# A change to a kernel

A Trainium2 kernel in raw Bass for eight cores. Each change is traced through the code before it is run; then its result is given, and at the end why.

## The inputs

From the reference program:

~~~python
D_MODEL = 1024
BATCH = 8
SEQ = 2048
DEPTH = 1
DEC_BATCH = 128
DEC_SEQ = 1
PAST_LEN = 16384
PAGE_SIZE = 128
D_CONV = D_MODEL
CONV_WIDTH = 31
D_POOL = D_MODEL
POOL_WINDOWS = (2, 4, 8, 16)
POOL_GROUPS = len(POOL_WINDOWS)
POOL_GW = D_POOL // POOL_GROUPS
POOL_MAX = 16
D_FF = ((8 * D_MODEL // 3 + 127) // 128) * 128
N_MOD = 9
D_IN = 2 * D_CONV + D_POOL + 2 * D_MODEL
DN_ALPHA = (2.0 * DEPTH) ** 0.25
DN_BETA = (8.0 * DEPTH) ** -0.25
FFN_RES = 0.5
LN_EPS = 1e-5
kernel_name = "gated_conv_pool_macaron_decoder_step"
def setup_inputs(seed: int = 0) -> dict:
    key = jax.random.key(seed)
    ks = jax.random.split(key, 32)
    f32 = jnp.float32
    def nrm(k, shape, scale):
        return jax.random.normal(k, shape, f32) * scale
    def gain(k, shape):
        return 1.0 + 0.05 * jax.random.normal(k, shape, f32)
    L = DEPTH
    return {
        "x_prompt": nrm(ks[0], (BATCH, SEQ, D_MODEL), 1.0),
        "x_sample": nrm(ks[1], (DEC_BATCH, DEC_SEQ, D_MODEL), 1.0),
        "state_conv": nrm(ks[2], (L, DEC_BATCH, CONV_WIDTH - 1, D_CONV), 0.5),
        "state_pool": nrm(ks[3], (L, DEC_BATCH, POOL_MAX - 1, D_POOL), 1.0),
        "c_prompt": nrm(ks[4], (BATCH, D_MODEL), 1.0),
        "c_sample": nrm(ks[5], (DEC_BATCH, D_MODEL), 1.0),
        "w_ada": nrm(ks[6], (L, D_MODEL, N_MOD * D_MODEL), 0.5 * D_MODEL ** -0.5),
        "b_ada": nrm(ks[7], (L, N_MOD * D_MODEL), 0.01),
        "ffn1_w_in": nrm(ks[8], (L, D_MODEL, 2 * D_FF), D_MODEL ** -0.5),
        "ffn1_w_out": nrm(ks[9], (L, D_FF, D_MODEL), DN_BETA * D_FF ** -0.5),
        "ln1_g": gain(ks[10], (L, D_MODEL)),
        "ln1_b": nrm(ks[11], (L, D_MODEL), 0.02),
        "w_in": nrm(ks[12], (L, D_MODEL, D_IN), D_MODEL ** -0.5),
        "conv_w": nrm(ks[13], (L, CONV_WIDTH, D_CONV), CONV_WIDTH ** -0.5),
        "conv_b": nrm(ks[14], (L, D_CONV), 0.02),
        "conv_ln_g": gain(ks[15], (L, D_CONV)),
        "conv_ln_b": nrm(ks[16], (L, D_CONV), 0.02),
        "w_conv_out": nrm(ks[17], (L, D_CONV, D_MODEL), D_CONV ** -0.5),
        "pool_w": nrm(ks[18], (L, POOL_GROUPS, POOL_GW, POOL_GW), POOL_GW ** -0.5),
        "pool_scale": 1.0 + 0.1 * jax.random.normal(ks[19], (L, D_POOL), f32),
        "w_pool_out": nrm(ks[20], (L, D_POOL, D_MODEL), D_POOL ** -0.5),
        "w_out": nrm(ks[21], (L, D_MODEL, D_MODEL), DN_BETA * D_MODEL ** -0.5),
        "ln2_g": gain(ks[22], (L, D_MODEL)),
        "ln2_b": nrm(ks[23], (L, D_MODEL), 0.02),
        "ffn2_w_in": nrm(ks[24], (L, D_MODEL, 2 * D_FF), D_MODEL ** -0.5),
        "ffn2_w_out": nrm(ks[25], (L, D_FF, D_MODEL), DN_BETA * D_FF ** -0.5),
        "ln3_g": gain(ks[26], (L, D_MODEL)),
        "ln3_b": nrm(ks[27], (L, D_MODEL), 0.02),
    }
~~~

## The kernel

This version passes the check below. Parts that the changes do not touch are left out, as marked.

~~~python
import numpy as np
from contextlib import ExitStack
import concourse.bass as bass
import concourse.mybir as mybir
from concourse.bass_utils import run_bass_kernel_spmd
F32 = mybir.dt.float32
BF16 = mybir.dt.bfloat16
AF = mybir.ActivationFunctionType
ALU = mybir.AluOpType
AX = mybir.AxisListType
D = 1024
KC = 8
DFF = 2816
FC = 22
NP = 1024
SW = 16
# ... lines 17 to 23 left out
NM = 256
# ... lines 25 to 29 left out
NTOEP = 7
# ... lines 31 to 38 left out
        self.tiles = [(c, nb) for c in range(0, w, nb)]
        self.nt = len(self.tiles)
        self.s = w > NP
GA = Grp("a", 1044, 348)
GB = Grp("b", 1024, 512)
# ... lines 44 to 50 left out
    def mark(self, *keys, step=1):
        self.n += step
        for k in keys:
            self.at[k] = self.n
        return self.sem, step
    def wait_ge(self, e, key):
        v = self.known.get(key, 0) if not self.known else self.known[key]
        if self.met.get(id(e), 0) < v:
            self.met[id(e)] = v
            e.wait_ge(self.sem, v)
# ... lines 61 to 63 left out
def emit(tables):
# ... lines 65 to 93 left out
    y_d = {"a": dout("y_a", [KC, 128, NP + SW]), "b": dout("y_b", [KC, 128, NP])}
# ... lines 95 to 105 left out
    with es:
        def sb(name, shape, dt=F32):
            return es.enter_context(nc.sbuf_tensor(name, list(shape), dt))
        ones_bf = sb("ones_bf", [128, 128], BF16)
# ... lines 110 to 122 left out
        VB = sb("VB", [128, KC * GA.W])
        VS = sb("VS", [128, NG * (GHAL + NM)], BF16)
# ... lines 125 to 127 left out
        mean_sb = sb("mean_sb", [128, GA.W])
        rstd_sb = sb("rstd_sb", [128, GA.W])
# ... lines 130 to 141 left out
        ps = es.enter_context(nc.psum_tensor("ps", [128, 8, 512], F32))
# ... lines 143 to 150 left out
        tst = VS[:, 0:7 * 1152].rearrange("p (s n) -> p s n", n=1152)
        conv = VB[:, 0:8192].rearrange("p (g n) -> p g n", n=NM)
# ... lines 153 to 156 left out
        XV = VB[:, :].rearrange("p (c n) -> p c n", n=GA.W)
        hpre = R[:, 14616:14616 + 8352].rearrange("p (c n) -> p c n", n=GA.W)
        shb = cin[:, :, :].rearrange("p c t -> p (c t)").bitcast(BF16)[:, 0:KC * 17].rearrange("p (c t) -> p c t", t=17)
        pre = [XS[:, i, :] for i in range(3)] + [mean_sb[:, :], rstd_sb[:, :]] + [
            R[:, 8352 + 2088 * i:8352 + 2088 * i + 2088].bitcast(F32) for i in range(3)]
        s1, s2 = mean_sb[:, 0:512], rstd_sb[:, 0:512]
        cms, crs = mean_sb[:, 512:512 + NM], rstd_sb[:, 512:512 + NM]
        rflat = ring[:, :, :].rearrange("p s n -> p (s n)")
        hflat = h_t["a"][:, :, :].rearrange("p c n -> p (c n)")
        tsqv = VS[:, 2816:2816 + KC * 192].rearrange("p (c n) -> p c n", n=192)
        kn = lambda a, n: a.rearrange("p (k n) -> p k n", n=n)
        mslot = [poolw[:, :, :, :].rearrange("p a b n -> p (a b n)").bitcast(F32), mean_sb[:, 0:NP], rstd_sb[:, 0:NP]]
# ... lines 169 to 177 left out
        class Quad:
            def __init__(self, g, hh, tbufs, other, xb, yb, cb):
# ... lines 180 to 182 left out
                self.hh, self.xb, self.yb, self.cb = hh, xb, yb, cb
                H, W = self.H, 2 * self.H
                self.W = W
                self.b11, self.b12 = hh[:, 0:4, 0:H], hh[:, 0:4, H:W]
                self.b21, self.b22 = hh[:, 4:8, 0:H], hh[:, 4:8, H:W]
                self.t1, self.t2, self.t4 = [kn(a[:, 0:4 * H], H) for a in tbufs]
                self.t3 = self.b12
                self.first = other[:, 6:8, :].rearrange("p c n -> p (c n)").bitcast(F32)
            def bank(self, banks):
                return ps[:, banks[0]:banks[0] + self.nh, 0:self.w]
# ... lines 193 to 197 left out
        Q1 = Quad(GB, h_t["b"], [xs_bf[:, 4176:6224], xs_bf[:, 0:2048], xs_bf[:, 2048:4096]], h_t["a"], ([0], [1]), [2], [3])
        QA = Quad(GA, h_t["a"], thirds(xs_bf), h_t["b"], ([0, 1], [2, 3]), [6, 7], [4, 5])
        QB = Quad(GB, h_t["b"], thirds(VS), h_t["a"], ([0], [1]), [2], [3])
        def wblock(v):
            return v[:, 0:4, 0:256], v[:, 4:8, 0:256], v[:, 0:4, 256:512], v[:, 4:8, 256:512]
        def chunk(base, g, c):
            return base[:, c * g.W:(c + 1) * g.W]
        def hp(c):
            return hpre[:, c, :]
        def pb(b, g):
            return ps[:, 3 * b:3 * b + g.nt, 0:g.NB]
        def pbs(b):
            return ps[:, 3 * b + 2, 328:344]
        def P3(ap, g):
            return ap.rearrange("p (t n) -> p t n", n=g.NB)
        def bank(b, g):
            return [(ps[:, 3 * b + i, 0:n], c0, n) for i, (c0, n) in enumerate(g.tiles)]
# ... lines 215 to 218 left out
        def pv(name, c):
            i = PV[name] * 8 + c
            return pT[:, i:i + 1]
        def pooled(g, c):
            return pool3[:, c * g.W:(c + 1) * g.W]
        def lnsum(g, i, r0, n):
            hh = h_t[g.name]
            return hh[:, 2 + 2 * i:4 + 2 * i, :].rearrange("p c n -> p (c n)").bitcast(F32)[:, r0:r0 + n]
        def m1_of(g, oc):
            return R[:, 8352 + oc * 2088:8352 + oc * 2088 + 2 * g.W].bitcast(F32) if oc < 5 else chunk(VB, g, oc)
        def pieces(b, g, c0, c1):
            out = []
            while c0 < c1:
                t, o = divmod(c0, g.NB)
                n = min(c1 - c0, g.NB - o)
                out.append((ps[:, 3 * b + t, o:o + n], c0, n))
                c0 += n
# ... lines 236 to 239 left out
        def fold_dst(n):
            return mean_sb[:, 0:1024].bitcast(BF16)[:, (n % 4) * 512:(n % 4) * 512 + 512]
# ... lines 242 to 244 left out
                  ("mb", "b", 5): 16, ("mb", "a", 1): 17}
        def paced(st, u):
            return u < 2 or u % 2 == 0 or st != "f2a" and u == FC - 1
        MID_FOLDS = [(), (), (0,), (3,), (6,), (9,), (12,), (15,)]
        FOLDS = [(), (), (1, 2), (4, 5), (7, 8), (10, 11), (13, 14), ()]
        GATE = {2: 0.5 / ALPHA, 5: 0.5 / ALPHA, 8: 0.5 / ALPHA}
# ... lines 251 to 256 stand in the diff
        def signal(name):
            if name not in signals:
                signals[name] = Signal(es.enter_context(nc.semaphore(name)), tables.get(name, {}))
            return signals[name]
        P = signal("pe_acc")
        A = signal("act_out")
        V = signal("dve_out")
        def DM(name):
            return signal("d_" + name)
# ... lines 266 to 280 left out
        def mod_wait(e, *ms):
            for m, c in ms:
                V.wait_ge(e, ("mod", (8 * m + c) // 4))
        class Steps:
            def __init__(self):
                self.gens = []
            def add(self, g):
                self.gens.append(g)
            def step(self, n=1):
                for _ in range(n):
                    while self.gens:
                        try:
                            next(self.gens[0])
                            break
                        except StopIteration:
                            self.gens.pop(0)
            def drain(self):
                while self.gens:
                    self.step()
        def tensor_program(e):
            bg = Steps()
            held = {}
            def take(banks, sig, key):
                for b in banks:
                    if b in held:
                        held[b][0].wait_ge(e, held[b][1])
                    held[b] = (sig, key)
            def take_group(b, g, sig, key):
                take(range(3 * b, 3 * b + g.nt), sig, key)
            def mmk(outs, lt, rt, k, nk):
                ins = None
                for o, c0, n in outs:
                    ins = e.matmul(o, lt, rt[:, c0:c0 + n], start=(k == 0), stop=(k == nk - 1))
                return ins
            def ada(i, w=None, direct=None):
                key = ("ada", i)
                if direct is None:
# ... lines 318 to 323 left out
                A.wait_ge(e, "cT")
                bk = 6 + i % 2
                take([bk], V, ("mod", i))
                ins = None
                for m in range(4):
                    for k in range(KC):
# ... lines 330 to 344 stand in the diff
                yield
                for k in range(KC + 2):
                    yield
            def early(j, i0, i1):
                key = ("f1a", j // 2)
                v = wv(key, KC, 512)
                for b in range(2):
# ... lines 352 to 354 left out
                    ins = None
                    for k in range(i0, i1):
# ... lines 357 to 359 left out
                        ins = mmk(bank(b, GA), v[:, k, o:o + 128], hp(k), k, KC)
                    if i1 == KC:
                        ins.then_inc(*P.mark(("early", j, b)))
            def shift_bias():
                take([6], V, "shift1")
                for j in range(4):
                    key = ("f1a", j // 2)
                    v = wv(key, KC, 512)
                    for b in range(2):
# ... lines 369 to 371 left out
                        for k in range(KC):
                            ins = e.matmul(ps[:, 6, i * 17:(i + 1) * 17], v[:, k, o:o + 128], shb[:, k, :],
                                           start=(k == 0), stop=(k == KC - 1))
                    if j % 2:
                        ins.then_inc(*P.mark(("shift", j // 2), ("lo", key), ("hi", key)))
            def ffn_in(g, st, ln, hook, b0=0):
                hh = h_t[g.name]
                for blk in range(b0, FC // 2):
                    key = (st, blk)
                    v = wv(key, KC, 512)
                    for jj in range(2):
                        j = 2 * blk + jj
                        for b in range(2):
                            take_group(b, g, *((A, ("z", st, j)), (V, ("hid", st, j)))[b])
                            o = b * 256 + jj * 128
                            for k in range(KC):
# ... lines 388 to 391 left out
                                ins = mmk(bank(b, g), v[:, k, o:o + 128], hh[:, k, :], k, KC)
                                if k == 3 and jj and b:
                                    ins.then_inc(*P.mark(("lo", key)))
                            ins.then_inc(*P.mark(("gu", st, j, b), *([("hi", key)] if jj and b else [])))
                        hook(j)
            def winograd(g, q, st, ln, hook):
                def prod(u, n, banks, left, right, start):
                    jj = u % 2
                    ins = None
                    for k in range(4):
                        for i, b in enumerate(banks):
                            ins = e.matmul(ps[:, b, 0:q.w], left[:, k, jj * 128:(jj + 1) * 128], right[:, k, i * q.w:(i + 1) * q.w],
# ... lines 404 to 407 left out
                    ins.then_inc(*P.mark(("p", st, u, n), *more))
                def quarters(u):
                    return wblock(wv((st, u // 2), KC, 512))
                def p1(u):
# ... lines 412 to 415 left out
                    take(q.xb[u % 2], V, ("m1", st, u))
                    prod(u, 1, q.xb[u % 2], quarters(u)[0], q.b11, True)
                def p2(u):
# ... lines 419 to 422 left out
                    take(q.cb, V, ("c11", st, u))
# ... lines 424 to 432 left out
                def p5(u):
                    V.wait_ge(e, ("S", st, u // 2, 1))
                    V.wait_ge(e, ("T", st, 1))
                    take(q.yb, V, ("c12", st, u))
                    prod(u, 5, q.yb, wsum[st][(u // 2 + 1) % 2][1], q.t1, True)
                def p6(u):
# ... lines 439 to 441 left out
                    prod(u, 6, q.xb[u % 2], wsum[st][(u // 2 + 1) % 2][2], q.t2, False)
# ... lines 443 to 481 left out
            def ffn_out(g, st, fin, hook, mid=None):
                for oc in range(KC):
# ... lines 484 to 486 left out
                    for k in range(FC):
# ... lines 488 to 493 left out
                        ins = mmk(bank(oc % 2, g), v[:, k, :], hid(g, k), k, FC)
                        if k == 10:
                            ins.then_inc(*P.mark(("lo", key)))
                    ins.then_inc(*P.mark(("o", st, oc), ("hi", key)))
                    hook(oc)
            def fold_step(n):
# ... lines 500 to 504 left out
                take([6 + c % 2], A, ("fold", n))
                e.matmul(ps[:, 6 + c % 2, :], poolw[:, gi, 0, ic * 128:(ic + 1) * 128], src[:, 2 * gi, :],
                         start=True, stop=False)
                e.matmul(ps[:, 6 + c % 2, :], poolw[:, gi, 1, ic * 128:(ic + 1) * 128], src[:, 2 * gi + 1, :],
                         start=False, stop=True).then_inc(*P.mark(("fold", n)))
            def conv_unit(st, u):
                take([6 + u % 2], A, ("csq", st, 2 * u + 1))
                for t in range(2):
# ... lines 513 to 516 left out
                    for d in range(ND):
                        ins = e.matmul(ps[:, 6 + u % 2, t * NM:(t + 1) * NM], toep[gi % NTOEP][:, d * 128:(d + 1) * 128],
                                       GP[:, gi, GHAL - d:GHAL - d + NM], start=(d == 0), stop=(d == ND - 1))
                ins.then_inc(*P.mark(("conv", st, u)))
            def conv_ln(st):
                V.wait_ge(e, ("cacc", st))
                DM("s_v").wait_ge(e, 0)
                take([6], V, ("cvar", st))
                for t in range(2):
                    ins = e.matmul(ps[:, 6, :], bones[:, :], scb[:, t].rearrange("p a n -> p (a n)"),
                                   start=(t == 0), stop=(t == 1))
                ins.then_inc(*P.mark(("cst", st)))
# ... lines 529 to 531 left out
            def sample_conv():
                yield
                V.wait_ge(e, "sbf")
                take([7], V, "sst")
                for c in range(KC):
                    ins = e.matmul(ps[:, 7, 0:32], ones_bf[:, :], sbf[:, c].rearrange("p a n -> p (a n)"),
                                   start=(c == 0), stop=(c == KC - 1))
                ins.then_inc(*P.mark("sst"))
                yield
                yield
            def proj(key, b, g, cc, rhs, before=None, order=None, done=(), free=False):
                v = wv(key, KC, 512)
                order = list(range(KC)) if order is None else list(order)
                for n, k in enumerate(order):
                    wsig(key, k // 4).wait_ge(e, key)
                    if before is not None:
                        before(k)
                    ins = mmk(bank(b, g), v[:, k, cc * 128:(cc + 1) * 128], rhs(k), n, KC)
                    if free and k == 3 and n < KC - 1:
                        ins.then_inc(*P.mark(("lo", key)))
                ins.then_inc(*P.mark(*done, *([("hi", key)] if free else []), *([("lo", key)] if free and order[-1] == 3 else [])))
            def gated(st, g, w_g0, ykey, name, rhs, before, order):
                hh = h_t[g.name]
                for half in range(2):
                    gk, yk = (st, "g%d" % (w_g0 + half)), (st, ykey, half)
                    for cc in range(4):
                        oc = half * 4 + cc
                        take_group(0, g, A, ("tanh", st, name, oc))
                        proj(gk, 0, g, cc, lambda k: hh[:, k, :], done=[("ga", st, name, oc)], free=cc == 3)
# ... lines 561 to 567 left out
            def mixer(st, g, ln):
                hh = h_t[g.name]
                hr = lambda k: hh[:, k, :]
# ... lines 571 to 580 left out
                bg.drain()
                for i, c in enumerate(UORD):
# ... lines 583 to 601 left out
                bg.drain()
                gated(st, g, 6, "co", "a", lambda c: chunk(VS, g, c), silu_ready, None)
                for oc in range(KC):
                    take_group(oc % 2, g, V, ("v", st, oc))
                    proj((st, "o", oc // 4), oc % 2, g, oc % 4, lambda c: pooled(g, c),
                         (lambda c: V.wait_ge(e, ("mg", st, c))) if oc == 0 else None, None, [("o", st, oc)], oc % 4 == 3)
            def tail(g, st, fin):
                n = TPARTS[2][1]
# ... lines 610 to 626 stand in the diff
                            V.wait_ge(e, ("hid", fin, k))
                            ins = e.matmul(ps[:, bk, 0:rn], v[:, k, :], hid(g, k)[:, r0:r0 + rn],
                                           start=(k == 0), stop=(k == FC - 1))
# ... lines 630 to 639 stand in the diff
            early(0, 0, 4)
            ada(3)
            early(0, 4, 8)
            early(1, 0, 8)
            early(2, 0, 8)
            ada(0, direct=VS[:, 0:SLOT])
            ada(1, direct=VS[:, SLOT:2 * SLOT])
# ... lines 647 to 650 left out
            bg.add(ln_stats(GA, "1a", GA.tiles))
            winograd(GB, Q1, "f1b", "0b", lambda u: bg.step(1) if paced("f1b", u) else None)
            bg.drain()
# ... lines 654 to 659 left out
            ffn_out(GB, "o1b", "f1b", hook_o1b, mid_o1b)
            bg.add(ln_stats(GB, "1b", GB.tiles))
            mixer("ma", GA, "1a")
            bg.add(ln_stats(GA, "2a", GA.tiles))
            mixer("mb", GB, "1b")
            bg.add(ln_stats(GB, "2b", GB.tiles, 4))
# ... lines 666 to 669 left out
            bg.drain()
            ffn_out(GA, "o2a", "f2a", lambda oc: None)
            bg.add(ln_stats(GA, "3a", GA.tiles))
            winograd(GB, QB, "f2b", "2b", lambda u: bg.step(1) if paced("f2b", u) else None)
            bg.drain()
            tail(GB, "t", "f2b")
        def scalar_program(e):
            bg = Steps()
            def act(out, in_, func, *keys, bias=0.0, scale=1.0):
                e.activation(out=out, in_=in_, func=func, bias=bias, scale=scale).then_inc(*A.mark(*keys))
            def ln(g, name, bname, mod, tiles, behind, bk=6):
                hh = h_t[g.name]
                r0, rn = tiles[0][0], sum(n for _, n in tiles)
                for sig, key in behind:
                    sig.wait_ge(e, key)
                for i, (c0, n) in enumerate(tiles):
                    P.wait_ge(e, ("st", name, i))
                    act(mean_sb[:, c0:c0 + n], ps[:, bk, 0:n], AF.Copy, ("ms", name, i))
                    act(rstd_sb[:, c0:c0 + n], ps[:, bk, 0:n], AF.Square, ("ms2", name, i))
                    if i < len(tiles) - 1:
                        yield
                rs = rstd_sb[:, r0:r0 + rn]
                V.wait_ge(e, ("var", name, len(tiles) - 1))
                act(rs, rs, AF.Ln, ("lnl", name), bias=epsT[:, 1:2])
                A.wait_ge(e, ("lnl", name))
                act(rs, rs, AF.Exp, ("rstd", name), scale=-0.5)
                yield
                for k in range(KC + 2):
                    c = k - 1
                    if 0 <= c < KC:
                        v = chunk(VB, g, c)[:, r0:r0 + rn]
                        V.wait_ge(e, ("lnv", name, c))
                        act(v, v, AF.Identity, ("lnb", name, c), bias=pv(bname, c))
                        if mod is not None:
                            A.wait_ge(e, ("lnb", name, c))
                            mod_wait(e, (mod, c), (mod + 1, c))
                            act(hh[:, c, 0:NP], v[:, 0:NP], AF.Identity, ("h", name, c), bias=modp(mod, c), scale=modp(mod + 1, c))
                    yield
# ... lines 708 to 719 left out
            def winograd(q, st, ln, hook):
                def take_snap(name, n, free, u):
# ... lines 722 to 724 left out
                    act(q.split(q.snap(name, u)), q.bank(q.xb[u % 2]), AF.Copy, (name, st, u))
# ... lines 726 to 764 left out
            def conv_ln(st, g):
# ... lines 766 to 774 left out
                for k in range(NG // 2 + 1):
                    u = k - 1
                    if u >= 0:
                        c = u // 2
                        for t in range(2):
# ... lines 780 to 785 left out
                            act(slst[:, c % 4, gi % 4, :], conv[:, gi, :], AF.Silu, ("cs", st, gi),
                                bias=cpv[:, 2, gi:gi + 1], scale=cpv[:, 1, gi:gi + 1])
# ... lines 788 to 813 left out
            def mixer(st, g, behind, other):
# ... lines 815 to 824 left out
                bg.drain()
                def conv_unit(u):
# ... lines 827 to 837 left out
                    for t in range(2):
# ... lines 839 to 841 left out
                        act(sq[:, t * NM:(t + 1) * NM], pc, AF.Square, ("csq", st, gi), bias=cpv[:, 0, gi:gi + 1])
                for i, c in enumerate(UORD):
# ... lines 844 to 851 left out
                    if st == "mb":
                        act(U[:, :, 0:UH], uhalo[:, c, :, :], AF.Copy, ("U0", st, i))
                    if g.s:
                        for q in range(NQ):
                            for ap, cc, n in pieces(b, g, q * NM, (q + 1) * NM):
                                act(U[:, q, UH + cc - q * NM:UH + cc - q * NM + n], ap, AF.Copy, ("Um", st, i))
                        act(ups[:, c, :], pbs(b), AF.Copy, ("U", st, i))
                    else:
                        act(U[:, :, UH:UR], pb(b, g).rearrange("p t (q n) -> p (t q) n", n=NM), AF.Copy, ("Um", st, i), ("U", st, i))
                    A.wait_ge(e, ("Um", st, i))
                    act(uhalo[:, c, :, :], U[:, :, NM:UR], AF.Copy, ("uh", st, i))
# ... lines 863 to 871 left out
                bg.drain()
# ... lines 873 to 879 left out
            for i in range(1, KC, 2):
                e.dma_start(out=chunk(VB, GA, i), in_=x_d["a"][i]).then_inc(*DM("s_x%d" % i).mark(0, step=16))
# ... lines 882 to 886 left out
            for c in (1, 4, 6):
                DM("s_x%d" % c).wait_ge(e, 0)
                mod_wait(e, (0, c), (1, c))
                act(h_t["a"][:, c, 0:NP], chunk(VB, GA, c)[:, 0:NP], AF.Identity, ("h", "0a", c), bias=modp(0, c), scale=modp(1, c))
            keep(3)
            ffn_in(GA, "f1a", [], lambda j: finish_early(j - 4) if j < 8 else None, 2)
            def h0b(c):
# ... lines 894 to 896 left out
                act(h_t["b"][:, c, 0:NP], XS[:, c % 2, 0:NP], AF.Identity, ("h", "0b", c), bias=modp(0, c), scale=modp(1, c))
# ... lines 898 to 905 left out
            bg.add(ln(GA, "1a", "ln1_b", 3, GA.tiles, [(V, ("fe", 3)), (A, ("fez", 2))]))
            winograd(Q1, "f1b", "1a", lambda u: bg.step(1) if paced("f1b", u) else None)
            bg.drain()
            def fold_step(n):
                P.wait_ge(e, ("fold", n))
                if n < 4:
                    V.wait_ge(e, ("lnv", "1a", 7))
                else:
                    DM("s_wo%d" % (n % 4)).wait_ge(e, n - 4)
                act(fold_dst(n), ps[:, 6 + n % 2, :], AF.Copy, ("fold", n))
            V.wait_ge(e, ("hid", "f1b", FC - 1))
            for oc in range(KC):
                for n in MID_FOLDS[oc]:
                    fold_step(n)
                square(GB, "o1b", oc)
                for n in FOLDS[oc]:
                    fold_step(n)
            bg.add(ln(GB, "1b", "ln1_b", 3, GB.tiles, [(DM("s_wo%d" % n), 12 + n) for n in range(4)] + [(V, ("lnv", "1a", 7))]))
            mixer("ma", GA, [(V, ("sum", "1b"))], "1b")
            bg.add(ln(GA, "2a", "ln2_b", 6, GA.tiles, [(V, ("cn", "ma", 15))]))
            mixer("mb", GB, [(V, ("sum", "2a"))], "2a")
            bg.add(ln(GB, "2b", "ln2_b", 6, GB.tiles, [(V, ("cn", "mb", 15))], 4))
            winograd(QA, "f2a", "2b", lambda u: bg.step(1) if paced("f2a", u) else None)
            bg.drain()
# ... lines 930 to 932 left out
            bg.add(ln(GA, "3a", "ln3_b", None, GA.tiles, [(V, ("lnv", "2b", 7))]))
            winograd(QB, "f2b", "3a", lambda u: bg.step(1) if paced("f2b", u) else None)
            bg.drain()
            V.wait_ge(e, ("hid", "f2b", FC - 1))
            hh = h_t["b"]
            for part, (r0, rn) in enumerate(TPARTS):
                st = "t%d" % part
                for oc in range(KC):
                    v = chunk(VB, GB, oc)[:, r0:r0 + rn]
                    V.wait_ge(e, ("v", st, oc))
                    if part < 2:
                        if oc == 2:
                            V.wait_ge(e, ("ls", st, 1))
                        if oc < 2 and part == 1:
                            V.wait_ge(e, ("sum", "3b0"))
# ... lines 948 to 971 stand in the diff
                e.tensor_tensor(out=out, in0=in0, in1=in1, op=op).then_inc(*V.mark(*keys))
            def stt(out, in0, scalar, in1, op0, op1, *keys):
                e.scalar_tensor_tensor(out=out, in0=in0, scalar=scalar, in1=in1, op0=op0, op1=op1).then_inc(*V.mark(*keys))
            def tsc(out, in0, s1_, s2_, op0, op1, *keys):
                e.tensor_scalar(out=out, in0=in0, scalar1=s1_, scalar2=s2_, op0=op0, op1=op1).then_inc(*V.mark(*keys))
            def tmul(out, in0, s, *keys):
# ... lines 978 to 984 left out
            def ada(i):
                src = ps[:, 6 + i % 2, 0:68].rearrange("p (m t) -> p m t", t=17)
                dst = modT[:, 4 * i:4 * i + 4, :]
                bb = baT[:, 4 * i:4 * i + 4].unsqueeze(2).to_broadcast([128, 4, 17])
                m = i // 2
                DM("s_p").wait_ge(e, 1)
                P.wait_ge(e, ("ada", i))
                if m in (1, 4, 7):
                    stt(dst, src, 1.0, bb, ALU.add, ALU.add, ("mod", i))
                elif m in GATE:
                    V.wait_ge(e, ("ba", m))
# ... lines 996 to 1009 stand in the diff
                if g.s and mod is not None:
                    mset(hh[:, :, NP + SW:g.W], 0.0, ("hpad", name))
                yield
                for k in range(KC + 2):
                    c = k - 2
                    if mod is not None and g.s and c >= 0:
                        t = ts[:, 4 + c % 2, :]
                        mod_wait(e, (mod, c), (mod + 1, c))
                        A.wait_ge(e, ("lnb", name, c))
                        if c >= 2:
                            V.wait_ge(e, ("hs", name, c - 2))
                        tt(t, chunk(VB, g, c)[:, NP:NP + SW], mods(mod + 1, c), ALU.mult, ("hst", name, c))
                        V.wait_ge(e, ("hst", name, c))
                        tt(hh[:, c, NP:NP + SW], t, mods(mod, c), ALU.add, ("hs", name, c))
                    if k < KC:
                        v = chunk(VB, g, k)[:, r0:r0 + rn]
                        V.wait_ge(e, ("v", st, k))
                        V.wait_ge(e, ("sum", name))
                        tt(v, v, ms, ALU.subtract, ("lnc", name, k))
                        V.wait_ge(e, ("lnc", name, k))
                        A.wait_ge(e, ("rstd", name))
                        stt(v, v, pv(gname, k), rs, ALU.mult, ALU.mult, ("lnv", name, k))
                    yield
            def ffn_in(g, st, hook, b0=0):
                for j in range(2 * b0, FC):
# ... lines 1035 to 1040 left out
                    tt(P3(hid(g, j), g), pb(1, g), P3(z, g), ALU.mult, ("hid", st, j))
                    hook(j)
            def weight_sum(st, b, *which):
# ... lines 1044 to 1047 left out
                for i in which:
# ... lines 1049 to 1054 left out
                    x, y, op = {1: (a21, a22, ALU.add), 2: (a22, w[3], ALU.subtract), 3: (a11, a21, ALU.subtract),
                                4: (a12, w[2], ALU.subtract)}[i]
                    tt(w[i], x, y, op, ("S", st, b, i))
            def token_sum(q, st, i):
# ... lines 1059 to 1062 left out
                out, x, y = {1: (q.t1, q.b12, q.b11), 2: (q.t2, q.b22, q.t1), 3: (q.t3, q.b22, q.b12), 4: (q.t4, q.b21, q.t2)}[i]
                tt(out, x, y, ALU.subtract, ("T", st, i))
            def winograd(g, q, st, hook):
# ... lines 1066 to 1070 left out
                def mult1(u):
                    P.wait_ge(e, ("p", st, u, 4))
                    A.wait_ge(e, ("z11", st, u))
                    tt(q.split(hid(g, u)[:, 0:q.H]), q.bank(q.xb[u % 2]), q.split(q.snap("s1", u)), ALU.mult, ("m1", st, u))
# ... lines 1075 to 1084 left out
                def mult2(u):
                    A.wait_ge(e, ("z12", st, u))
                    V.wait_ge(e, ("c22", st, u))
                    tt(hid(g, u)[:, q.H:q.W], q.snap("s16", u), q.snap("s167", u), ALU.mult, ("hid", st, u))
# ... lines 1089 to 1101 left out
            def sums(g, st, name, oc, r0, n):
                if oc == 0:
                    return
                hh = h_t[g.name]
                for i in range(2):
                    a = chunk(VB, g, oc)[:, r0:r0 + n] if i == 0 else scr[oc % 2][:, r0:r0 + n]
                    acc = lnsum(g, i, r0, n)
# ... lines 1109 to 1112 left out
                    if oc == 1:
                        first = chunk(VB, g, 0)[:, r0:r0 + n] if i == 0 else scr[0][:, r0:r0 + n]
# ... lines 1115 to 1120 left out
            def resid(g, st, name, oc, gm, x, inplace, r0=0, n=None, pp=None, summed=True):
# ... lines 1122 to 1126 left out
                if g.s:
                    t, t2 = ts[:, oc % 2, :], ts[:, 2 + oc % 2, :]
# ... lines 1129 to 1131 left out
                    if inplace:
                        V.wait_ge(e, ("t", st, oc))
                        tt(t2, x[:, NP:NP + SW], t, ALU.add, ("t2", st, oc))
                        V.wait_ge(e, ("t2", st, oc))
# ... lines 1136 to 1176 left out
            def sample_conv_state(c):
# ... lines 1178 to 1184 left out
                e.tensor_scalar_add(out=ctx[:, c, :], in0=ctx[:, c, :], scalar1=pv("conv_b", c)).then_inc(*V.mark(("scs", c)))
# ... lines 1186 to 1338 left out
            def mixer(st, g, name, xsig):
# ... lines 1340 to 1365 left out
                bg.drain()
# ... lines 1367 to 1384 left out
                bg.drain()
# ... lines 1386 to 1395 left out
            mset(ones_bf[:, :], 1.0 / D, "ones")
# ... lines 1397 to 1400 left out
            for m, f in GATE.items():
                tmul(baT[:, m * 8:(m + 1) * 8], baT[:, m * 8:(m + 1) * 8], f, ("ba", m))
# ... lines 1403 to 1415 left out
            for c in (0, 2, 3, 5, 7):
                mod_wait(e, (0, c), (1, c))
                DM("s_x%d" % c).wait_ge(e, 0)
                tsc(h_t["a"][:, c, 0:NP], chunk(VB, GA, c)[:, 0:NP], modp(1, c), modp(0, c), ALU.mult, ALU.add, ("h", "0a", c))
            tt(ctx[:, :, :], XV[:, :, NP:NP + SW], modT[:, 8:16, 1:17], ALU.mult, ("hst", "0a"))
# ... lines 1421 to 1423 left out
            p6 = ps[:, 6, 0:136].rearrange("p (i t) -> p i t", t=17)
# ... lines 1425 to 1440 left out
            for oc in range(KC):
                A.wait_ge(e, ("h", "0a", 6))
                V.wait_ge(e, ("hst", "0a"))
                resid(GA, "o1a", "1a", oc, 2, chunk(VB, GA, oc), True)
# ... lines 1445 to 1457 left out
            bg.add(ln(GA, "1a", "ln1_g", 3, GA.tiles, "o1a"))
# ... lines 1459 to 1461 left out
            winograd(GB, Q1, "f1b", lambda u: bg.step(1) if paced("f1b", u) else None)
            bg.drain()
            for oc in range(KC):
# ... lines 1465 to 1471 left out
                resid(GB, "o1b", "1b", oc, 2, XS[:, oc % 3, 0:GB.W], False)
            bg.add(ln(GB, "1b", "ln1_g", 3, GB.tiles, "o1b"))
            mixer("ma", GA, "2a", None)
            bg.add(ln(GA, "2a", "ln2_g", 6, GA.tiles, "ma"))
            mixer("mb", GB, "2b", None)
            bg.add(ln(GB, "2b", "ln2_g", 6, GB.tiles, "mb", 4))
# ... lines 1478 to 1483 left out
            bg.drain()
# ... lines 1485 to 1494 left out
            bg.add(ln(GA, "3a", "ln3_g", None, GA.tiles, "o2a"))
            V.wait_ge(e, ("v", "o2a", 7))
            P.wait_ge(e, ("o", "o2a", 7))
            winograd(GB, QB, "f2b", lambda u: bg.step(1) if paced("f2b", u) else None)
            bg.drain()
            for part, (r0, rn) in enumerate(TPARTS):
# ... lines 1501 to 1532 stand in the diff
                s = ring_uses[key] % NSLOT
                m = (n // 256) * 128
                a, z = ((0, m), (m, n))[h]
                i = ring_uses[key]
                if i >= NSLOT:
                    old, m_old = uses[i - NSLOT]
# ... lines 1539 to 1655 left out
        def sync_program(e):
            bg = Steps()
            def ln(g, name, mod, dst, tiles):
                r0, rn = tiles[0][0], sum(n for _, n in tiles)
                for i in range(len(tiles)):
                    yield
                for k in range(KC + 2):
                    c = k - 1
                    if 0 <= c < KC:
                        v = chunk(VB, g, c)[:, r0:r0 + rn]
                        A.wait_ge(e, ("lnb", name, c))
                        if mod is None:
                            nn = min(rn, (NP + SW if g.s else NP) - r0)
                            e.dma_start(out=dst[c][:, r0:r0 + nn], in_=v[:, 0:nn]).then_inc(*DM("yo%d" % c).mark((name, c), step=16))
                        else:
                            if g.s:
                                pass
                            e.dma_start(out=dst[c], in_=v).then_inc(*DM("xo%d" % c).mark((name, c), step=16))
                    yield
# ... lines 1675 to 1698 left out
            def mixer(st, g, prev, x1):
# ... lines 1700 to 1714 left out
                bg.drain()
# ... lines 1716 to 1718 left out
                def siluln(c):
                    d_ = chunk(VS, g, c)[:, 0:NP]
# ... lines 1721 to 1738 left out
            for i in range(0, KC, 2):
                e.dma_start(out=chunk(VB, GA, i), in_=x_d["a"][i]).then_inc(*DM("s_x%d" % i).mark(0, step=16))
# ... lines 1741 to 1743 left out
            for gi in range(NG):
# ... lines 1745 to 1747 left out
                e.dma_start(out=tp_dr[gi], in_=tst[:, gi % 7, :]).then_inc(*DM("tw%d" % (gi % 7)).mark(gi, step=16))
            for c in range(KC):
# ... lines 1750 to 1754 left out
                e.dma_start(out=XS[:, c % 2, 0:GB.W], in_=x_d["b"][c]).then_inc(*DM("xi%d" % (c % 2)).mark(("0b", c), step=16))
# ... lines 1756 to 1759 left out
            bg.add(ln(GA, "1a", 3, xr_d["a", 1], GA.tiles))
            for j in range(FC):
                bg.step(1)
            bg.drain()
            P.wait_ge(e, ("p", "f1b", FC - 1, 3))
            for c in range(3):
                if c == 1:
                    e.dma_start(out=VS[:, FO:FO + SLOT].bitcast(F32), in_=pool_w[:, :]).then_inc(*DM("s_pw").mark(0, step=16))
                feed("o1b", x_d["b"], None, GB.W, c)
# ... lines 1769 to 1772 left out
            for oc in range(KC):
                if oc > 0:
                    feed("o1b", x_d["b"], None, GB.W, oc + 2)
                for n in MID_FOLDS[oc] + FOLDS[oc]:
                    fold_out(n)
            bg.add(ln(GB, "1b", 3, xr_d["b", 1], GB.tiles))
            mixer("ma", GA, "o1b", xr_d["a", 1])
            bg.add(ln(GA, "2a", 6, xr_d["a", 2], GA.tiles))
            mixer("mb", GB, "ma", xr_d["b", 1])
# ... lines 1782 to 1787 left out
            bg.add(ln(GB, "2b", 6, xr_d["b", 2], GB.tiles))
            for j in range(FC):
                bg.step(1)
            bg.drain()
# ... lines 1792 to 1794 left out
            bg.add(ln(GA, "3a", None, y_d["a"], GA.tiles))
            for j in range(FC):
                bg.step(1)
            bg.drain()
            V.wait_ge(e, ("v", "o2a", 7))
            def feed_tail(part, c):
                slots = YSLOTS[part]
                if c >= KC:
                    return
                r0, rn = TPARTS[part]
                if c >= len(slots):
                    V.wait_ge(e, ("v", "t%d" % part, c - len(slots)))
                else:
                    P.wait_ge(e, ("p", "f2b", 19 if part < 2 else 21, 3))
                DM("xo%d" % c).wait_ge(e, ("2b", c))
                e.dma_start(out=slots[c % len(slots)][:, 0:rn], in_=xr_d["b", 2][c][:, r0:r0 + rn]).then_inc(
                    *DM("xt%d%d" % (part, c % len(slots))).mark(c, step=16))
            for part in range(3):
                for c in range(len(YSLOTS[part])):
                    feed_tail(part, c)
# ... lines 1815 to 1831 stand in the diff
        with nc.Block() as block:
            block.tensor(tensor_program)
            block.scalar(scalar_program)
            block.vector(vector_program)
            block.gpsimd(gpsimd_program)
            block.sync(sync_program)
# ... lines 1838 to 1841 left out
def _consts():
# ... lines 1843 to 1848 left out
    for g, w in enumerate(POOL_W):
# ... lines 1850 to 1861 left out
def make_in_maps(x_prompt, x_sample, state_conv, state_pool, c_prompt, c_sample,
# ... lines 1863 to 1865 left out
                 ffn2_w_in, ffn2_w_out, ln3_g, ln3_b):
    f = lambda a: np.ascontiguousarray(np.asarray(a, dtype=np.float32))
    mask, bones, invc = _consts()
    pvec = np.concatenate([_fm(f(v)[0]) for v in
                           (ln1_g, ln1_b, ln2_g, ln2_b, ln3_g, ln3_b, conv_b, conv_ln_g, conv_ln_b, pool_scale)], axis=1)
    cw = f(conv_w)[0]
    V = np.zeros((32, 4, NG, ND, 4), np.float32)
# ... lines 1873 to 1914 left out
def kernel(**inputs):
# ... lines 1916 to 1921 left out
    yp, ys, ncp, npp, ncs, nps = [], [], [], [], [], []
    for i in range(8):
# ... lines 1924 to 1926 left out
        yp.append(yg.transpose(0, 4, 3, 1, 2).reshape(2 * NP, D))
# ... lines 1928 to 1937 left out
    return (c(np.stack(yp, axis=0)), c(np.concatenate(ys, axis=0)), c(np.stack(ncp, axis=0)[None]),
            c(np.stack(npp, axis=0)[None]), c(np.concatenate(ncs, axis=0)[None]), c(np.concatenate(nps, axis=0)[None]))
~~~

## The check

Each version is built for the chip and then run in the instruction-level simulator with its race detector on. The run must end, and the outputs must be finite and agree with the reference within bounds. A version can fail by a data race, a semaphore race, a deadlock, NaN or inf, wrong values, a read of memory that it has not written, or a refusal by the build. The simulator fills memory that was never written with NaN and refuses most reads of bytes that still belong to an earlier tile.

## Change 1, to the kernel above

~~~diff
--- before.py
+++ after.py
@@ -251,6 +251,8 @@
         UORD = (6, 0, 4, 2, 7, 1, 5, 3)
         SLAST = {"o1a": "1a", "o1b": "1b", "ma": "2a", "mb": "2b", "o2a": "3a"}
         TPARTS = ((0, 512), (512, 320), (832, 192))
+        TSTEP = (2, 2, 1, 2, 1, 2, 1, 2)
+        TBANK = (2, 5, 0, 3)
         YSLOTS = [[xsl[:, 0:512], xsl[:, 512:1024]], [xsl[:, 1024:1344], xsl[:, 1344:1664]],
                   [xsl[:, 1664 + 192 * i:1856 + 192 * i] for i in range(7)]]
         signals = {}
@@ -330,15 +332,16 @@
                         ins = e.matmul(ps[:, bk, m * 17:(m + 1) * 17], v[:, k, m * 128:(m + 1) * 128], cT[:, k, :],
                                        start=(k == 0), stop=(k == KC - 1))
                 ins.then_inc(*P.mark(key, ("lo", key), ("hi", key)))
-            def ln_stats(g, ln, tiles, bk=6):
+            def ln_stats(g, ln, tiles, bk=6, bk2=None):
                 hh = h_t[g.name]
+                bk2 = bk + 1 if bk2 is None else bk2
                 for i, (c0, n) in enumerate(tiles):
                     V.wait_ge(e, ("sum", ln))
                     V.wait_ge(e, "ones")
                     take([bk], A, ("ms2", ln, i))
-                    take([bk + 1], V, ("var", ln, i))
+                    take([bk2], V, ("var", ln, i))
                     e.matmul(ps[:, bk, 0:n], ones_bf[:, :], hh[:, 0, c0:c0 + n], start=True, stop=True)
-                    e.matmul(ps[:, bk + 1, 0:n], ones_bf[:, :], hh[:, 1, c0:c0 + n], start=True,
+                    e.matmul(ps[:, bk2, 0:n], ones_bf[:, :], hh[:, 1, c0:c0 + n], start=True,
                              stop=True).then_inc(*P.mark(("st", ln, i)))
                     if i < len(tiles) - 1:
                         yield
@@ -610,17 +613,19 @@
                 c0 = TPARTS[2][0]
                 hh = h_t[g.name]
                 def stat(c):
-                    A.wait_ge(e, ("tsq", c))
                     if c == 0:
                         take([6], V, "tvar")
                         take([7], V, "tvar")
-                    e.matmul(ps[:, 6, 0:n], ones_bf[:, :], hh[:, c, c0:c0 + n], start=(c == 0), stop=(c == KC - 1))
+                    A.wait_ge(e, ("tcp", c))
+                    e.matmul(ps[:, 6, 0:n], ones_bf[:, :], hh[:, c, c0:c0 + n], start=(c == 0),
+                             stop=(c == KC - 1)).then_inc(*P.mark(("tsm", c)))
+                    (V if c == KC - 1 else A).wait_ge(e, ("tsq", c))
                     e.matmul(ps[:, 7, 0:n], ones_bf[:, :], tsqv[:, c, :], start=(c == 0),
                              stop=(c == KC - 1)).then_inc(*P.mark(("tst", c)))
                 for part, (r0, rn) in enumerate(TPARTS):
                     for oc in range(KC):
                         v = wsl[oc].rearrange("p (k n) -> p k n", n=128)
-                        bk = 3 * (oc % 2) + part if part < 2 else (2, 5, 0, 3, 1, 4)[oc % 6]
+                        bk = 3 * (oc % 2) + part if part < 2 else TBANK[oc % 4]
                         DM("wt%d" % oc).wait_ge(e, 0)
                         take([bk], V, ("v", st + str(part), oc))
                         for k in range(FC):
@@ -630,10 +635,11 @@
                         ins.then_inc(*P.mark(("o", st + str(part), oc)))
                         if part == 2 and oc > 1:
                             stat(oc - 2)
-                        bg.step(1 if part < 2 else 2)
-                    bg.drain()
+                        bg.step(1 if part < 2 else TSTEP[oc])
+                    if part != 1:
+                        bg.drain()
                     if part < 2:
-                        bg.add(ln_stats(g, "3b%d" % part, [(r0, rn)]))
+                        bg.add(ln_stats(g, "3b%d" % part, [(r0, rn)], *((1, 4) if part else ())))
                 stat(KC - 2)
                 stat(KC - 1)
             ada(2)
@@ -948,24 +954,24 @@
                         act(scr[oc % 2][:, r0:r0 + rn], v, AF.Square, ("sq", st, oc))
                     else:
                         act(hh[:, oc, r0:r0 + rn], v, AF.Copy, ("tcp", oc))
-                        act(tsqv[:, oc, :], v, AF.Square, ("tsq", oc))
-                    bg.step(1 if part < 2 else 2)
-                bg.drain()
+                        if oc < KC - 1:
+                            act(tsqv[:, oc, :], v, AF.Square, ("tsq", oc))
+                    bg.step(1 if part < 2 else TSTEP[oc])
+                if part != 1:
+                    bg.drain()
                 if part < 2:
-                    bg.add(ln(GB, "3b%d" % part, "ln3_b", None, [(r0, rn)], [(V, ("lnv", "3a", 7))]))
+                    bg.add(ln(GB, "3b%d" % part, "ln3_b", None, [(r0, rn)], [(V, ("lnv", "3a", 7))], *((1,) if part else ())))
             c0, n = TPARTS[2]
-            P.wait_ge(e, ("tst", KC - 1))
-            act(mean_sb[:, c0:c0 + n], ps[:, 6, 0:n], AF.Copy, "tms")
+            P.wait_ge(e, ("tsm", KC - 1))
             act(rstd_sb[:, c0:c0 + n], ps[:, 6, 0:n], AF.Square, "tms2")
             V.wait_ge(e, "tvar")
             act(rstd_sb[:, c0:c0 + n], rstd_sb[:, c0:c0 + n], AF.Ln, "tln", bias=epsT[:, 1:2])
             A.wait_ge(e, "tln")
             act(rstd_sb[:, c0:c0 + n], rstd_sb[:, c0:c0 + n], AF.Exp, "trstd", scale=-0.5)
             V3 = VB[:, 0:KC * NP].rearrange("p (c n) -> p c n", n=NP)[:, :, c0:c0 + n]
-            for i in range(2):
-                for c in range(4 * i, 4 * i + 4, 2):
-                    V.wait_ge(e, ("tmul", i))
-                    act(V3[:, c, :], V3[:, c, :], AF.Identity, ("ty", c), bias=pv("ln3_b", c), scale=pv("ln3_g", c))
+            V.wait_ge(e, ("tmul", 0))
+            for c in range(4):
+                act(V3[:, c, :], V3[:, c, :], AF.Identity, ("ty", c), bias=pv("ln3_b", c), scale=pv("ln3_g", c))
         def vector_program(e):
             bg = Steps()
             def tt(out, in0, in1, op, *keys):
@@ -996,14 +1002,15 @@
                     stt(dst, src, GATE[m], bb, ALU.mult, ALU.add, ("mod", i))
                 else:
                     tt(dst, src, bb, ALU.add, ("mod", i))
-            def ln(g, name, gname, mod, tiles, st, bk=6):
+            def ln(g, name, gname, mod, tiles, st, bk=6, bk2=None):
                 hh = h_t[g.name]
+                bk2 = bk + 1 if bk2 is None else bk2
                 r0, rn = tiles[0][0], sum(n for _, n in tiles)
                 for i, (c0, n) in enumerate(tiles):
                     rs = rstd_sb[:, c0:c0 + n]
                     P.wait_ge(e, ("st", name, i))
                     A.wait_ge(e, ("ms2", name, i))
-                    tt(rs, ps[:, bk + 1, 0:n], rs, ALU.subtract, ("var", name, i))
+                    tt(rs, ps[:, bk2, 0:n], rs, ALU.subtract, ("var", name, i))
                     if i < len(tiles) - 1:
                         yield
                 ms, rs = mean_sb[:, r0:r0 + rn], rstd_sb[:, r0:r0 + rn]
@@ -1501,32 +1508,39 @@
                 st = "t%d" % part
                 for oc in range(KC):
                     slots = YSLOTS[part]
-                    bk = 3 * (oc % 2) + part if part < 2 else (2, 5, 0, 3, 1, 4)[oc % 6]
+                    bk = 3 * (oc % 2) + part if part < 2 else TBANK[oc % 4]
                     DM("xt%d%d" % (part, oc % len(slots))).wait_ge(e, oc)
                     for c in range(oc + 1):
                         DM("yo%d" % c).wait_ge(e, ("3a", c))
                     resid(GB, st, "3b%d" % part, oc, 8, slots[oc % len(slots)][:, 0:rn], False, r0, rn, ps[:, bk:bk + 1, 0:rn], part < 2)
-                    bg.step(1 if part < 2 else 2)
-                bg.drain()
+                    if part == 2 and oc == KC - 1:
+                        v = chunk(VB, GB, oc)[:, r0:r0 + rn]
+                        V.wait_ge(e, ("v", st, oc))
+                        tt(tsqv[:, oc, :], v, v, ALU.mult, ("tsq", oc))
+                    bg.step(1 if part < 2 else TSTEP[oc])
+                if part != 1:
+                    bg.drain()
                 if part < 2:
-                    bg.add(ln(GB, "3b%d" % part, "ln3_g", None, [(r0, rn)], st))
+                    bg.add(ln(GB, "3b%d" % part, "ln3_g", None, [(r0, rn)], st, *((1, 4) if part else ())))
             c0, n = TPARTS[2]
+            V3 = VB[:, 0:KC * NP].rearrange("p (c n) -> p c n", n=NP)[:, :, c0:c0 + n]
+            b4 = lambda a: a.unsqueeze(1).to_broadcast([128, 4, n])
+            vs = [V3[:, 0:4, :], V3[:, 4:8, :]]
+            rs = rstd_sb[:, c0:c0 + n]
+            P.wait_ge(e, ("tsm", KC - 1))
+            V.wait_ge(e, ("v", "t2", KC - 1))
+            tt(vs[0], vs[0], b4(ps[:, 6, 0:n]), ALU.subtract, ("tsub", 0))
             P.wait_ge(e, ("tst", KC - 1))
             A.wait_ge(e, "tms2")
-            tt(rstd_sb[:, c0:c0 + n], ps[:, 7, 0:n], rstd_sb[:, c0:c0 + n], ALU.subtract, "tvar")
-            V3 = VB[:, 0:KC * NP].rearrange("p (c n) -> p c n", n=NP)[:, :, c0:c0 + n]
-            b4 = lambda a: a[:, c0:c0 + n].unsqueeze(1).to_broadcast([128, 4, n])
-            vs = [V3[:, 0:4, :], V3[:, 4:8, :]]
-            V.wait_ge(e, ("v", "t2", KC - 1))
-            for i, v in enumerate(vs):
-                tt(v, v, b4(mean_sb), ALU.subtract, ("tsub", i))
+            tt(rs, ps[:, 7, 0:n], rs, ALU.subtract, "tvar")
+            tt(vs[1], vs[1], b4(ps[:, 6, 0:n]), ALU.subtract, ("tsub", 1))
             for i, v in enumerate(vs):
                 A.wait_ge(e, "trstd")
                 V.wait_ge(e, ("tsub", i))
-                tt(v, v, b4(rstd_sb), ALU.mult, ("tmul", i))
-                for c in range(4 * i + 1, 4 * i + 4, 2):
-                    V.wait_ge(e, ("tmul", i))
-                    tsc(V3[:, c, :], V3[:, c, :], pv("ln3_g", c), pv("ln3_b", c), ALU.mult, ALU.add, ("ty", c))
+                tt(v, v, b4(rs), ALU.mult, ("tmul", i))
+            for c in range(4, 8):
+                V.wait_ge(e, ("tmul", 1))
+                tsc(V3[:, c, :], V3[:, c, :], pv("ln3_g", c), pv("ln3_b", c), ALU.mult, ALU.add, ("ty", c))
         def gpsimd_program(e):
             uses = []
             def load_half(key, src, n, h):
@@ -1815,17 +1829,17 @@
             for part, (r0, rn) in enumerate(TPARTS):
                 for oc in range(KC):
                     feed_tail(part, oc + len(YSLOTS[part]))
-                    bg.step(1 if part < 2 else 2)
-                bg.drain()
+                    bg.step(1 if part < 2 else TSTEP[oc])
+                if part != 1:
+                    bg.drain()
                 if part < 2:
                     bg.add(ln(GB, "3b%d" % part, None, y_d["b"], [(r0, rn)]))
             c0, n = TPARTS[2]
             V3 = VB[:, 0:KC * NP].rearrange("p (c n) -> p c n", n=NP)[:, :, c0:c0 + n]
-            for i in range(2):
-                for c in range(4 * i, 4 * i + 4):
-                    (V if c % 2 else A).wait_ge(e, ("ty", c))
-                e.dma_start(out=y_d["b"][4 * i:4 * i + 4, :, c0:c0 + n].rearrange("c p n -> p c n"),
-                            in_=V3[:, 4 * i:4 * i + 4, :]).then_inc(*DM("yp%d" % i).mark(0, step=16))
+            for i in (0, 2, 1, 3):
+                (V if i > 1 else A).wait_ge(e, ("ty", 2 * i + 1))
+                e.dma_start(out=y_d["b"][2 * i:2 * i + 2, :, c0:c0 + n].rearrange("c p n -> p c n"),
+                            in_=V3[:, 2 * i:2 * i + 2, :]).then_inc(*DM("yp%d" % i).mark(0, step=16))
             for name, s in list(signals.items()):
                 if name.startswith("d_"):
                     s.wait_ge(e, "all")
~~~

### Trace

1. The hunks, in order.
 - Constants: `TSTEP` (sum 13) and `TBANK` = (2,5,0,3).
 - `ln_stats`: a second bank argument `bk2`.
 - Tensor tail: `stat(c)` gains `("tsm", c)` and takes `("tsq", 7)` from V. Part 2 uses `TBANK`, part 1 is no longer drained, and its stats use banks 1 and 4.
 - Scalar tail: tsq 7 and the `tms` copy are gone. Square waits `("tsm", 7)`, and ACT finishes chunks 0–3.
 - Vector `ln`: `bk2`.
 - Vector tail: tsq 7 moves here. Both subtractions read `ps[:, 6, 0:n]` directly, and DVE finishes chunks 4–7.
 - Sync tail: `TSTEP`, and four stores on `yp0`..`yp3`.

2. Generator position. Is the deferred 3b1 generator started at the same place on every engine? With one tile, tensor, scalar, vector and sync generators each yield 1 + 10 = 11 times. 3b0 takes 8 steps in part 1. In part 2, oc 0 takes steps 9 and 10; oc 1 takes step 11 and step 12, which pops 3b0 and starts 3b1. Part 2 ends at step 8 + 13 = 21, and the drain runs the 22nd, k = 9, which does no work. All four programs agree.

3. Does that start deadlock? After resid t2 oc 1, V waits `("st","3b1",0)` and `("ms2","3b1",0)`. PE emits the stats after o t2 1; it needs `("sum","3b1")`, which resid of part 1 precedes, and takes banks 1 and 4, held by v t1 6 and v t1 7. Scalar reaches its start after tcp/tsq of oc 1, which need only v t2 1. ACT then waits `var`, which V issues after ms2. Nothing waits backwards. At oc 2, `stat(0)` needs tcp 0 and tsq 0, already ahead on ACT. Sync oc 0 feeds chunk 7 after v t2 0, before V needs it at oc 7. No cycle.

4. Banks. Part 2 writes 2,5,0,3,2,5,0,3. The take at oc 4 waits v t2 0, and V computes the same `TBANK[oc % 4]`. 3b1 has banks 1 and 4 alone: ACT reads bank 1, V reads bank 4. `stat(0)` takes bank 6 against ms2 of 3b0 and bank 7 against var of 3b0, both earlier. These banks close.

5. Can tcp now overwrite data that 3b1 still needs? Its stats read rows 0 and 1 at 512:832; tcp writes columns 832:1024. The fp32 sums of part 1 occupy fp32 columns 512:832 of a row pair, which is columns 0:640 of the odd row. Row 2's 832:1024 aliases fp32 416:512, part 0's sum, already finished. VB, mean and rstd also split at 832. Disjoint.

6. tsq 7 on V: it waits `("v","t2",7)`, takes two SBUF inputs in the same partitions, and writes tsqv row 7. `stat(7)` waits `("tsq",7)` on V before its bank 7 matmul. For c = 0..6 the wait stays on A. No row lacks a writer.

7. Does the in-place tsub outrun ACT's reads of v? `("tsub", 0)` waits `("tsm", 7)`; PE emitted that after `A.wait_ge(e, ("tcp", 7))`, and ACT marks tsq 0–6 before tcp 7. Those reads are done. `mean_sb[:, 832:]` has no remaining reader in the printed tail, so dropping tms loses nothing.

8. Operands. `tt(vs[0], vs[0], b4(ps[:, 6, 0:n]), ...)` has one PSUM input and SBUF output. `tvar` has one PSUM input also. The broadcast shape is [128,4,192] on both sides. Legal.

9. Who reads bank 6, and when? Scalar:
 `P.wait_ge(e, ("tsm", KC - 1))`
 `act(rstd_sb[:, c0:c0 + n], ps[:, 6, 0:n], AF.Square, "tms2")`
 Vector:
 `P.wait_ge(e, ("tsm", KC - 1))`
 `V.wait_ge(e, ("v", "t2", KC - 1))`
 `tt(vs[0], vs[0], b4(ps[:, 6, 0:n]), ALU.subtract, ("tsub", 0))`
 Is either read ordered against the other? V's `A.wait_ge(e, "tms2")` stands after tsub 0. In this closing part ACT first waits on V at `tvar`, after the Square. The v t2 7 wait is already met, because tcp 7 depends on it. So one PE increment releases both: ACT reads 192 columns of all partitions of bank 6 while DVE reads the same 192 columns four times. Before the change ACT alone read bank 6, and V touched bank 7 after tms2. The question stays open.

10. Is an unordered read pair a fault? The Trainium skill's PSUM page says two different engines on one bank and quadrant at once raise `PSUM_COLLISION`, ACT read with DVE read included, with wrong data for the readers. The data themselves have no writer in flight: PE's last bank 6 write is tsm 7, and its following matmul goes to bank 7. A detector that looks only for a write in the pair would stay silent; one that follows banks would report it.

11. The second subtraction, `("tsub", 1)`, comes after the tms2 wait, so its bank 6 read is ordered behind ACT's. tvar reads bank 7 after `("tst", 7)`. `tln` waits tvar, `trstd` follows tln, and tmul waits trstd and its tsub. The rstd chain is closed.

12. Finish. ACT writes ty 0–3 after tmul 0; V writes ty 4–7 after tmul 1. Sync order (0,2,1,3) waits A ty 1, V ty 5, A ty 3, V ty 7, each covering the lower chunk by count on its FIFO engine. The stores cover chunks 2i and 2i+1, and each `yp` has one DMA. No semaphore is shared between the new stores.

13. Weighing. Scheduling, aliasing, values and stores all close. One place remains: ACT's Square and DVE's tsub 0 read bank 6 from the same release with no edge between them, on every schedule. Results in a value model would be right, so the forecast is a PSUM bank conflict. The doubt is whether a read against a read is reported.

Verdict before the run: it fails with a data race (chance of passing: 46 in 100).

### Result

The version failed with a data race.

~~~text
PsumBankConflict: PSUM bank conflict (core 0): Activation READ(ps) and the earlier DVE READ(ps) both use PSUM bank 6, partitions 0-31, and nothing orders them: the earlier instruction is DVE instruction #1352 and engine Activation is only synchronized with DVE instructions through #1351.
Prior Instruction I-15059 : DVE TensorTensor out=[dt.float32@VB_set+832:[[8352, 128], [1024, 4], [1, 192]]] in=[dt.float32@VB_set+832:[[8352, 128], [1024, 4], [1, 192]], dt.float32@ps_set+3072:[[4096, 128], [0, 4], [1, 192]]] op=AluOpType.subtract  update:S[dve_out]++1
Current Instruction I-12233 : ACT Activation out=[dt.float32@rstd_sb_set+832:[[1044, 128], [1, 192]]] in=[dt.float32@ps_set+3072:[[4096, 128], [1, 192]], 0, 1, 0] func=ActivationFunctionType.Square  update:S[act_out]++1
~~~

## Trying a fix

Step 9 found this fault: DVE #1352, prior instruction I-15059, is `("tsub", 0)`, and Activation's I-12233 is the `"tms2"` Square, synchronized with DVE only through #1351. The repair can put one bank 6 read behind the other; `"tms2"` is already marked and awaited just below.

~~~diff
--- before.py
+++ after.py
@@ -1530,7 +1530,7 @@
             P.wait_ge(e, ("tsm", KC - 1))
             V.wait_ge(e, ("v", "t2", KC - 1))
+            A.wait_ge(e, "tms2")
             tt(vs[0], vs[0], b4(ps[:, 6, 0:n]), ALU.subtract, ("tsub", 0))
             P.wait_ge(e, ("tst", KC - 1))
-            A.wait_ge(e, "tms2")
             tt(rs, ps[:, 7, 0:n], rs, ALU.subtract, "tvar")
             tt(vs[1], vs[1], b4(ps[:, 6, 0:n]), ALU.subtract, ("tsub", 1))
~~~

With the `"tms2"` wait in front, both DVE subtractions from bank 6 follow ACT's Square, and `"tvar"` still follows it too. The Square waits only for `("tsm", KC - 1)`, so no cycle arises, and no count or bank changes. The remaining risk is a second fault hidden so far, in the closing arithmetic behind the Square or in the last stores. Both close in the printed code, so a pass is likely. Chance of passing: 90 in 100.

The patched version passed the check.

The pass confirms that the missing order was the fault and that the deferred 3b1 generator and four stores hide no second one this check reports; the patched version was not run on a chip. The patch cures it, giving up the overlap of `("tsub", 0)` with the Square. Making ACT wait for `("tsub", 0)` would order the pair too. The forecast's "Both close in the printed code" rests partly on left-out `resid` and `sums`.

## Why change 1 failed

The deciding rule, in the message and the Trainium skill's PSUM page, is that two engines may not use one bank and quadrant unordered, reads included. Before the change only ACT read bank 6 here: it copied the mean to `mean_sb`, and DVE subtracted from there. The page's measured read pairs mostly gave the readers wrong data, so an overlap could harm the results on a chip; this kernel was not run there.

The trace in hindsight. Step 9 decided it, and the patched version's pass bears it out. The recounts hold: 2+2+1+2+1+2+1+2 = 13, generators of 1 + 10 = 11 yields, step 21 at the end of part 2, and fp32 512:832 as columns 0:640 of the odd row. The result settles step 10's doubt: the detector follows banks and reports a read against a read. Steps 3 and 5 rest partly on the left-out bodies of `resid` and `sums`, and step 7 speaks only of the printed tail.

To carry over. When a change lets a second engine access a PSUM bank directly, as here by dropping an SBUF copy, check that the two engines' accesses to that bank and quadrant are ordered, even where both only read.
